# Give the first gate/up column block of the second half its own staging buffer in the gain/bias region, with split store semaphores and the last five w_down transform steps moved later

A Trainium2 kernel in raw Bass, reviewed for correctness before it was run.

## The reference

~~~python
import math
import jax, jax.numpy as jnp
from jax import lax
import numpy as np
D_MODEL = 1024
BATCH = 1
SEQ = 2048
DEPTH = 1
CHUNK = 64
N_META = 16
N_MIXERS = 3
POOL_WINDOWS = (2, 4, 8, 16)
N_POOL_GROUPS = len(POOL_WINDOWS)
POOL_GROUP = D_MODEL // N_POOL_GROUPS
N_HEADS = 8
HEAD_DIM = D_MODEL // N_HEADS
KV_LATENT = D_MODEL // 4
IDX_HEADS = 8
IDX_DIM = 64
TOPK_MAX = 256
Q_BLOCK = 128
CONV_WIDTH = 3
D_FF = -(-8 * D_MODEL // (3 * 256)) * 256
B_PROJ = D_MODEL + KV_LATENT + IDX_HEADS * IDX_DIM + IDX_DIM + IDX_HEADS
ALPHA = (2.0 * DEPTH) ** 0.25
BETA = (8.0 * DEPTH) ** -0.25
LN_EPS = 1e-5
kernel_name = "hybrid_pool_dsa_shortconv_deepnorm_trunk"
def _n_of_kind(kind):
    return (DEPTH - kind + N_MIXERS - 1) // N_MIXERS
def _chunk_ids(t):
    pos = jnp.arange(t)
    return jnp.where(pos < N_META, 0, 1 + (pos - N_META) // CHUNK)
def layer_norm(x, g, b):
    xf = x.astype(jnp.float32)
    mu = jnp.mean(xf, axis=-1, keepdims=True)
    var = jnp.mean(jnp.square(xf - mu), axis=-1, keepdims=True)
    y = (xf - mu) * lax.rsqrt(var + LN_EPS) * g.astype(jnp.float32) + b.astype(jnp.float32)
    return y.astype(x.dtype)
def swiglu_ffn(x, w_gu, w_down):
    gate, up = jnp.split(x @ w_gu, 2, axis=-1)
    return (jax.nn.silu(gate) * up) @ w_down
def pool_mixer(x, w_in, w_group, scale, w_out):
    b, t, _ = x.shape
    u = (x @ w_in).reshape(b, t, N_POOL_GROUPS, POOL_GROUP)
    cs = jnp.cumsum(u.astype(jnp.float32), axis=1)
    cs = jnp.pad(cs, ((0, 0), (1, 0), (0, 0), (0, 0)))
    hi = jnp.arange(t) + 1
    pooled = []
    for g, w in enumerate(POOL_WINDOWS):
        lo = jnp.maximum(hi - w, 0)
        win = cs[:, hi, g] - cs[:, lo, g]
        pooled.append(win / (hi - lo).astype(jnp.float32)[None, :, None])
    pooled = jnp.stack(pooled, axis=2).astype(x.dtype)
    y = jnp.einsum('btgc,gce->btge', pooled - u, w_group).reshape(b, t, D_MODEL)
    return (y * scale) @ w_out
def short_conv_mixer(x, w_in, conv_w, w_out):
    t = x.shape[1]
    bg, cg, hv = jnp.split(x @ w_in, 3, axis=-1)
    z = jnp.pad(cg * hv, ((0, 0), (CONV_WIDTH - 1, 0), (0, 0)))
    conv = sum(z[:, k:k + t] * conv_w[k] for k in range(CONV_WIDTH))
    return (bg * conv) @ w_out
def dsa_mixer(x, n_keys, w_in, w_uk, w_uv, w_out):
    b, t, _ = x.shape
    topk = min(TOPK_MAX, n_keys // 4)
    proj = x @ w_in
    o = 0
    q = proj[..., o:o + D_MODEL].reshape(b, t, N_HEADS, HEAD_DIM); o += D_MODEL
    c_kv = proj[..., o:o + KV_LATENT]; o += KV_LATENT
    q_idx = proj[..., o:o + IDX_HEADS * IDX_DIM].reshape(b, t, IDX_HEADS, IDX_DIM); o += IDX_HEADS * IDX_DIM
    k_idx = proj[..., o:o + IDX_DIM].astype(jnp.float32); o += IDX_DIM
    w_idx = proj[..., o:o + IDX_HEADS]
    nblk = -(-t // Q_BLOCK)
    tp = nblk * Q_BLOCK
    cid_all = _chunk_ids(tp)
    cid_k = cid_all[:t]
    def to_blocks(a):
        a = jnp.pad(a, [(0, 0), (0, tp - t)] + [(0, 0)] * (a.ndim - 2))
        return jnp.moveaxis(a.reshape(b, nblk, Q_BLOCK, *a.shape[2:]), 1, 0)
    def attend_block(args):
        qb, qib, wib, cq = args
        s = jnp.einsum('bqhd,bsd->bqhs', qib.astype(jnp.float32), k_idx)
        score = jnp.einsum('bqhs,bqh->bqs', jax.nn.relu(s), wib.astype(jnp.float32))
        allowed = cid_k[None, :] <= cq[:, None]
        score = jnp.where(allowed[None], score, -jnp.inf)
        top_val, top_idx = lax.top_k(score, topk)
        valid = top_val > -jnp.inf
        kv_sel = jax.vmap(lambda c, i: c[i])(c_kv, top_idx)
        q_lat = jnp.einsum('bqhd,hdl->bqhl', qb, w_uk)
        logits = jnp.einsum('bqhl,bqkl->bqhk', q_lat, kv_sel).astype(jnp.float32)
        logits = jnp.where(valid[:, :, None, :], logits * (HEAD_DIM ** -0.5), -jnp.inf)
        p = jax.nn.softmax(logits, axis=-1).astype(kv_sel.dtype)
        return jnp.einsum('bqhk,bqkl->bqhl', p, kv_sel)
    ctx = lax.map(attend_block, (to_blocks(q), to_blocks(q_idx), to_blocks(w_idx),
                                 cid_all.reshape(nblk, Q_BLOCK)))
    ctx = jnp.moveaxis(ctx, 0, 1).reshape(b, tp, N_HEADS, KV_LATENT)[:, :t]
    out = jnp.einsum('bthl,hld->bthd', ctx, w_uv).reshape(b, t, D_MODEL)
    return out @ w_out
def setup_inputs(seed: int = 0) -> dict:
    key = jax.random.key(seed)
    ks = iter(jax.random.split(key, 32))
    n_a, n_b, n_c = _n_of_kind(0), _n_of_kind(1), _n_of_kind(2)
    def nrm(shape, scale):
        return jax.random.normal(next(ks), shape, jnp.float32) * scale
    def near_one(shape):
        return 1.0 + nrm(shape, 0.02)
    d = D_MODEL
    return {
        "x": nrm((BATCH, SEQ, d), 1.0),
        "meta": nrm((N_META, d), 1.0),
        "a_w_in": nrm((n_a, d, d), d ** -0.5),
        "a_w_group": nrm((n_a, N_POOL_GROUPS, POOL_GROUP, POOL_GROUP), POOL_GROUP ** -0.5),
        "a_scale": near_one((n_a, d)),
        "a_w_out": nrm((n_a, d, d), BETA * d ** -0.5),
        "b_w_in": nrm((n_b, d, B_PROJ), d ** -0.5),
        "b_w_uk": nrm((n_b, N_HEADS, HEAD_DIM, KV_LATENT), HEAD_DIM ** -0.5),
        "b_w_uv": nrm((n_b, N_HEADS, KV_LATENT, HEAD_DIM), KV_LATENT ** -0.5),
        "b_w_out": nrm((n_b, d, d), BETA * d ** -0.5),
        "c_w_in": nrm((n_c, d, 3 * d), d ** -0.5),
        "c_conv": nrm((n_c, CONV_WIDTH, d), CONV_WIDTH ** -0.5),
        "c_w_out": nrm((n_c, d, d), BETA * d ** -0.5),
        "ln_mix_g": near_one((DEPTH, d)),
        "ln_mix_b": nrm((DEPTH, d), 0.02),
        "ffn_w_gu": nrm((DEPTH, d, 2 * D_FF), d ** -0.5),
        "ffn_w_down": nrm((DEPTH, D_FF, d), BETA * D_FF ** -0.5),
        "ln_ffn_g": near_one((DEPTH, d)),
        "ln_ffn_b": nrm((DEPTH, d), 0.02),
    }
def reference(x, meta, a_w_in, a_w_group, a_scale, a_w_out, b_w_in, b_w_uk, b_w_uv,
              b_w_out, c_w_in, c_conv, c_w_out, ln_mix_g, ln_mix_b, ffn_w_gu,
              ffn_w_down, ln_ffn_g, ln_ffn_b):
    b, seq, d = x.shape
    h = jnp.concatenate([jnp.broadcast_to(meta[None].astype(x.dtype), (b, N_META, d)), x], axis=1)
    for i in range(DEPTH):
        kind, j = i % N_MIXERS, i // N_MIXERS
        if kind == 0:
            m = pool_mixer(h, a_w_in[j], a_w_group[j], a_scale[j], a_w_out[j])
        elif kind == 1:
            m = dsa_mixer(h, seq, b_w_in[j], b_w_uk[j], b_w_uv[j], b_w_out[j])
        else:
            m = short_conv_mixer(h, c_w_in[j], c_conv[j], c_w_out[j])
        h = layer_norm(ALPHA * h + m, ln_mix_g[i], ln_mix_b[i])
        h = layer_norm(ALPHA * h + swiglu_ffn(h, ffn_w_gu[i], ffn_w_down[i]), ln_ffn_g[i], ln_ffn_b[i])
    return h[:, N_META:]
_drawn_inputs = setup_inputs
def setup_inputs(seed=0):
    import zlib
    import numpy as np
    out = dict(_drawn_inputs(seed))
    spreads = {}
    factors = {'meta': 8.0, 'a_scale': 6.832, 'ln_mix_b': 2.743, 'ln_ffn_g': 2.882, 'ln_ffn_b': 2.903}
    for name, (base, spread) in spreads.items():
        noise = np.random.default_rng([zlib.crc32(name.encode()), seed]).standard_normal(out[name].shape)
        drawn = base * np.exp(spread * noise) if base else spread * noise
        out[name] = __import__('jax').numpy.asarray(drawn.astype(out[name].dtype))
    for name, factor in factors.items():
        out[name] = (out[name] * factor).astype(out[name].dtype)
    return out
~~~

## The kernel before

This version passed the check below.

Parts that the change does not touch are left out, as marked.

~~~python
import functools
import math
from contextlib import ExitStack
import concourse.bass as bass
from concourse import mybir
F32 = mybir.dt.float32
F32R = mybir.dt.float32r
ALU = mybir.AluOpType
ACT = mybir.ActivationFunctionType
P = 128
TOK = 512
CW = 256
WINDOWS = (2, 4, 8, 16)
GROUPS = len(WINDOWS)
EPS = 1e-5
ALPHA = 2.0 ** 0.25
LO_AT = 32
H = max(WINDOWS)
KB = 1024
NP = 7
def trunk(nc, x, x_t, meta_t, w_in, w_group_t, scale, w_out, mix_g, mix_b, w_gu, w_down, ffn_g, ffn_b,
          out, fold_dram, h_dram, hf_dram, af_dram, wt_dram, a22_dram):
    SEQ, D = x.shape
    N_META = meta_t.shape[2]
    JF = w_gu.shape[0]
    KT = D // P
    BLOCKS = SEQ // TOK
    TT = TOK // P
    PAIRS = D // CW
    HALVES = D // TOK
    KC = KT // 2
    MIXC = KT // KC
    CHUNK = KT * CW
# ... lines 34 to 36 left out
    UNITS = 4 * JF
    HALF_UNITS = 2 * JF
    MT = SEQ // 2 // P
# ... lines 40 to 43 left out
    OUT_BANK = [[4, 5, 0, 1], [2, 3, 4, 5]]
    ADDS = HALVES * TT
# ... lines 46 to 48 left out
    with ExitStack() as ctx:
        def sb(name, shape, dt=F32):
            return ctx.enter_context(nc.sbuf_tensor(name, shape, dt))
        def sem(name):
            return ctx.enter_context(nc.semaphore(name))
# ... lines 54 to 64 left out
        raw = at("raw", X0, [P, 2, CHUNK])
        raw_first = at("raw_first", GB0, [P, CHUNK])
        stage = at("stage", G0, [P, 2, H + TOK])
        hist = at("hist", G0 + 5 * KB, [P, KT, H])
# ... lines 69 to 71 left out
        nat = at("nat", N0, [P, 2, D])
        gb = at("gb", GB0, [P, 2, D])
        meta_s = act_sb[:, KT + GROUPS].rearrange("p s t -> p (s t)").rearrange("p (k m) -> p k m", m=P)
        idle_rows = act_sb[:, KT + GROUPS + 1, 0, :]
# ... lines 76 to 80 left out
        FA_AT = (32, 48, 64, 80, 96, 0, 16)
        fa = [[at(f"fa{i}", R0 + FA_AT[i] * KB, [P, 2, TT, KC, P], F32R) for i in range(NP)]]
        fa.append([at("fb0", Z0, [P, 2, TT, KC, P], F32R)])
        fa[1] += [at(f"fb{i}", R0 + FA_AT[i - 1] * KB, [P, 2, TT, KC, P], F32R) for i in range(1, NP)]
        fs = [at(f"fs{n}", off, [P, TT, KC, P]) for n, off in enumerate((N0, V0, G0))]
        wf = at("wf", W0, [P, 8, 2, KC, P], F32R)
        wr = at("wr", X0, [P, 2, 4, KC * P])
        wt = at("wt", X0 + 16 * KB, [P, 3, KC * P])
        g = at("g", G0, [P, 4, TOK])
        up22 = at("up22", G0 + 8 * KB, [P, TOK])
        s5 = at("s5", G0 + 10 * KB, [P, TOK])
        sa = at("sa", R0 + FA_AT[-1] * KB, [P, 2, 2, TOK])
        sx = at("sx", R0 + (FA_AT[-1] + 8) * KB, [P, 2, 2, TOK])
        dt_raw = at("dt_raw", GB0, [P, 4, TOK // 2])
        dt_t = at("dt_t", GB0 + 4 * KB, [P, 4, TOK // 2])
        z0 = at("z0", R0, [P, MT, 2, TOK])
        z1 = at("z1", R0 + 96 * KB, [P, MT, 2, TOK])
        dw = at("dw", R0 + 32 * KB, [P, 16, 2, TOK], F32R)
        DA_AT = (X0, X0 + 11 * KB, R0 + 128 * KB)
        da = [at(f"da{n}", DA_AT[n], [P, 2, JF, P], F32R) for n in range(3)]
        dwr = at("dwr", N0, [P, 2, 2, TOK])
        dar = at("dar", V0, [P, 2, JF, P])
        hs = at("hs", Z0, [P, 2, D])
        ident = sb("ident", [P, P])
        scale_sb = sb("scale_sb", [P, KT])
        stats = sb("stats", [P, 2 * MT, HALVES, 6])
        mv = sb("mv", [P, 2 * MT, 2])
        var_eps = sb("var_eps", [P, 2 * MT])
        rstd = sb("rstd", [P, 2 * MT])
        minus_half = sb("minus_half", [P, TT])
        acc = ctx.enter_context(nc.psum_tensor("acc", [P, 6, TOK], F32))
        turn = ctx.enter_context(nc.psum_tensor("turn", [P, 2, TOK], F32))
# ... lines 113 to 122 left out
        fold_stored = [sem("fold_stored0"), sem("fold_stored1")]
        rows_stored = [sem(f"rows_stored{j}") for j in range(TT)]
        h0_landed = [sem(f"h0_landed{n}") for n in range(4)]
        tf_landed = sem("tf_landed")
        tf_stored = sem("tf_stored")
        pair_landed = sem("pair_landed")
        st_stored = [sem("st_stored0"), sem("st_stored1")]
        ss_stored = sem("ss_stored")
        a22_stored = sem("a22_stored")
        a22_landed = sem("a22_landed")
        fs_landed = [sem(f"fs_landed{n}") for n in range(3)]
        wr_landed = [sem("wr_landed0"), sem("wr_landed1")]
        a_stored = [sem("a_stored0"), sem("a_stored1")]
        sa_landed = sem("sa_landed")
        s_stored = sem("s_stored")
        dwr_landed = [sem("dwr_landed0"), sem("dwr_landed1")]
        dar_landed = [sem("dar_landed0"), sem("dar_landed1")]
        hz_landed = [sem(f"hz_landed{m}") for m in range(MT)]
        hs_landed = [sem("hs_landed0"), sem("hs_landed1")]
        out_stored = sem("out_stored")
        ident_zero = sem("ident_zero")
        ident_ready = sem("ident_ready")
        half_ready = sem("half_ready")
        group_hi_ready = sem("group_hi_ready")
        group_lo_ready = sem("group_lo_ready")
# ... lines 148 to 209 left out
        WOUT_PIECES = [[(e, slice(n * TOK, (n + 1) * TOK)) for e in range(2) for n in range(HALVES)]]
# ... lines 211 to 213 left out
        GROUP_PIECE = [slice(0, TOK), slice(TOK, 2 * TOK), slice(2 * TOK, GROUPS * TOK)]
        GROUP_TILES = [slice(KT, KT + 1), slice(KT + 1, KT + 2), slice(KT + 2, KT + GROUPS)]
# ... lines 216 to 228 left out
        LAST = BLOCKS - 1
        MIX_END = c_mix(LAST, PAIRS - 1) + 1
        ALL_ADDS = BLOCKS * ADDS
# ... lines 232 to 240 left out
        HF_OF = (0, 3, 4, 1, 5, 6, 2)
# ... lines 242 to 246 left out
        FS_SLOT = (0, 1, 0, 1, 0, 1, 2, 0, 1, 0, 1, 0, 1, 0)
# ... lines 248 to 252 left out
            return ss_mix if pi < 4 else ss_gu
        def w_source(n, i):
            r = wr[:, n % 2]
            return (r[:, 1], wt[:, 0], wt[:, 1], r[:, 0], r[:, 2], r[:, 3], wt[:, 2])[i]
        W_MADE = (0, 1, 3, 0, 2, 0, 4)
        TURN0 = 5
        FORM_HI = {(0, 0): NP - 1, (HALF_UNITS - 4, 3): NP, (HALF_UNITS - 2, 3): NP + 1}
        FORM_HI.update({(HALF_UNITS - 1, place): NP + q for place, q in ((1, 2), (3, 3), (5, 4), (6, 5))})
        FORM_LO = dict(FORM_HI)
        FORM_HI.update({(HALF_UNITS, 2): NP + 6})
        FORM_LO.update({(HALF_UNITS, 3): NP + 6})
        TF_STEPS = 2 * JF
        TF_UNITS = tuple(range(3, HALF_UNITS - 2)) + tuple(range(HALF_UNITS + 2, HALF_UNITS + 7))
        TF_STEP = {n: step for step, n in enumerate(TF_UNITS)}
        assert len(TF_UNITS) == TF_STEPS
        def pair_forms(pi):
            return hf_dram[pi // TT].rearrange("f j p n -> j p f n")[pi % TT]
        def turned_in(n):
            step, at_ = (n - TURN0) // 3, (n - TURN0) % 3
            return (TT + step, 2 * at_) if n >= TURN0 and step < TT and at_ < 2 else (None, None)
        TAKES = (1, 1, 1, 1, 1, 2, 1)
        def taken_by(t, m):
            return sum(TAKES[:t]) * MT + TAKES[t] * (m + 1)
        def down_bank(k):
            return acc[:, k % 8, :] if k % 8 < 6 else turn[:, k % 8 - 6, :]
        DP = (0, 2, 4, 6, 8, 10)
        DSTEPS = NP * MT
        LATE = 5
        UP_LAST = UNITS - 1
        @block.sync
        def _(sp):
            def load_chunk(c, slot, src):
                if c == c_in(0, 1):
                    sp.wait_ge(wout_lo_ready, wout_before(GROUPS))
                elif c > c_in(0, 1):
                    sp.wait_ge(w_lo_ready, after_fold(c - 2))
                src = src.rearrange("p a b -> p (a b)")
                sp.dma_start(raw_of(c, slot)[:, 0:src.shape[1]], src).then_inc(raw_landed[slot], 16)
            def load_wout(grp):
                if grp >= 2:
# ... lines 293 to 311 left out
            def store_fold(grp):
                sp.wait_ge(fold_a_staged, grp + 1)
                sp.wait_ge(fold_b_staged, grp + 1)
                for ct in range(2):
                    k = 2 * (GROUPS - 1 - grp) + ct
                    dst = fold_dram.rearrange("(n c) p k t -> c k p n t", n=HALVES)[k // KC, k % KC]
                    src = fold_st[:, grp, ct, :].rearrange("p (n t) -> p n t", n=HALVES)
                    sp.dma_start(dst, src).then_inc(fold_stored[grp % 2], 16)
            def load_group(n):
                cols = GROUP_PIECE[n]
                sp.dma_start(group_sb[:, cols], w_group_t[:, cols]).then_inc(group_landed[n], 16)
            def w_down_cols(w, step):
                half = slice(step % 2 * (TOK // 2), (step % 2 + 1) * (TOK // 2))
                return w[:, :, step // 2, half].rearrange("b p n -> p b n")
            def load_tform(step):
                if step:
                    sp.wait_ge(tf_made, 4 * step)
                else:
                    sp.wait_ge(ln_applied, BLOCKS * TT)
                sp.dma_start(dt_raw[:], w_down_cols(w_down, step)).then_inc(tf_landed, 16)
            def store_tform(step):
                sp.wait_ge(tf_made, 4 * (step + 1))
                sp.dma_start(w_down_cols(wt_dram, step), dt_t[:]).then_inc(tf_stored, 16)
            def load_h0(j):
                sp.wait_ge(rows_stored[j], 16)
                sp.dma_start(h0[:, j, :], h_rows[:, j, :]).then_inc(h0_landed[j], 16)
            def load_pair(pi):
                half, j = pi // TT, pi % TT
                if pi == TT:
                    sp.wait_ge(fa_lo, NP)
                    for row in range(TT):
                        sp.wait_ge(rows_stored[row], BLOCKS * 16)
# ... lines 344 to 364 left out
            def load_a22():
                sp.wait_ge(a22_stored, 16)
                sp.wait_ge(prod_done, NP * (HALF_UNITS - 1) + NP - 1)
                sp.dma_start(f32(fa[1][NP - 1]).rearrange("p s j k t -> p (s j k t)"), a22_dram).then_inc(a22_landed, 16)
            def load_unit(n):
# ... lines 370 to 378 left out
            def load_sa(j):
                if j == 0:
                    for n in range(2):
                        sp.wait_ge(a_stored[n], 16 * JF)
                    sp.wait_ge(prod_done, NP * HALF_UNITS)
                else:
                    sp.wait_ge(s_stored, 64 * j)
# ... lines 386 to 388 left out
            def store_s(j):
                sp.wait_ge(s_made, 4 * j + 4)
                for t, src in ((3, sx[:, 0]), (5, sx[:, 1]), (2, sa[:, 0]), (4, sa[:, 1])):
                    sp.dma_start(af_dram[t, :, :, j, :].rearrange("m p t -> p m t"),
                                 src.rearrange("p h t -> p (h t)").rearrange("p (m t) -> p m t", t=P)
                                 ).then_inc(s_stored, 16)
            def load_dw(t, q):
# ... lines 396 to 398 left out
                if w >= 2:
                    sp.wait_ge(dw_lo, (w - 1) // len(DP) * JF + (DP[(w - 1) % len(DP)]))
                n = min(2, JF - DP[q])
                blk = (1, 0, None, None, 3, None, None)[t]
                if blk is None:
                    sp.wait_ge(tf_stored, 16 * TF_STEPS)
                src = w_down[blk] if blk is not None else wt_dram[{2: 2, 3: 0, 5: 1, 6: 3}[t]]
                sp.dma_start(dwr[:, w % 2, 0:n, :], src[:, DP[q]:DP[q] + n, :]).then_inc(dwr_landed[w % 2], 16)
            def load_da(k):
                if k >= 2:
# ... lines 409 to 527 left out
            for n in range(UNITS):
# ... lines 529 to 542 left out
                if n in TF_STEP:
                    load_tform(TF_STEP[n])
                if n == TF_UNITS[-1] + 3:
                    sp.wait_ge(tf_stored, 16 * TF_STEPS)
                    for q, v in enumerate((ffn_g, ffn_b)):
                        sp.dma_start(gb[:, q, :], v.partition_broadcast(P)).then_inc(gb_landed, 16)
                if turned_in(n + 1)[1] == 0:
                    load_pair(turned_in(n + 1)[0])
                if n == TURN0 + 3 * TT:
                    load_form(NP)
                    load_form(NP + 1)
                if n == HALF_UNITS - 3:
                    store_a22()
                    load_form(NP + 2)
                if n == HALF_UNITS - 1:
                    load_form(NP + 3)
                    load_form(NP + 4)
# ... lines 560 to 562 left out
                if n == UP_LAST - 3:
                    load_dw(0, 0)
                    load_dw(0, 1)
                    load_da(0)
                    load_da(1)
            for q in range(2, len(DP)):
                load_dw(0, q)
            load_da(2)
            load_hz(0)
            load_hz(1)
            for k in range(DSTEPS):
                t, m = k // MT, k % MT
                if k + 3 == 2 * MT:
                    sp.wait_ge(s_stored, 64 * JF)
                    sp.wait_ge(a_stored[0], 16 * JF)
                    sp.wait_ge(a_stored[1], 32 * JF)
                if k + 3 < DSTEPS:
                    load_da(k + 3)
                if k == 2:
                    store_s(JF - 1)
                if k < 2:
                    load_hz(k + 2)
                elif 3 <= k < 7:
                    load_hz(k + 1)
                if t + 1 < NP:
                    for q in {1: (0, 1), 4: (2,), 6: (3,), 7: (4, 5)}.get(m, ()):
                        load_dw(t + 1, q)
                if t == 2 and m >= MT - 2:
# ... lines 591 to 601 left out
            sp.wait_ge(out_stored, (2 * MT + 1) * 16)
        @block.gpsimd
        def _(pool):
            def sub(out_, a, b):
                return nc.gpsimd.tensor_tensor(out_, a, b, ALU.subtract)
            def rstd_of(s):
                pool.wait_ge(var_ready, s + 1)
                nc.gpsimd.tensor_tensor(rstd[:, 0:TT], var_eps[:, 0:TT], minus_half[:], ALU.pow).then_inc(rstd_ready, 1)
            def tform(step):
                pool.wait_ge(tf_landed, 16 * (step + 1))
                if step:
                    pool.wait_ge(tf_stored, 16 * step)
                b21, b11, b12, b22 = (dt_raw[:, n] for n in range(4))
                sub(dt_t[:, 0], b12, b11).then_inc(tf_made, 1)
                sub(dt_t[:, 1], b22, b12).then_inc(tf_made, 1)
                pool.wait_ge(tf_made, 4 * step + 1)
                sub(dt_t[:, 2], b22, dt_t[:, 0]).then_inc(tf_made, 1)
                pool.wait_ge(tf_made, 4 * step + 3)
                sub(dt_t[:, 3], b21, dt_t[:, 2]).then_inc(tf_made, 1)
            def pair_sums(pi):
                st, ss = st_of(pi), ss_of(pi)
# ... lines 623 to 625 left out
                a21, a11, a12, a22 = (st[:, n] for n in range(4))
                nc.gpsimd.tensor_tensor(ss[:, 0], a21, a22, ALU.add).then_inc(ss_made, 1)
                sub(ss[:, 2], a11, a21).then_inc(ss_made, 1)
                pool.wait_ge(ss_made, 4 * pi + 1)
                sub(ss[:, 1], ss[:, 0], a11).then_inc(ss_made, 1)
                pool.wait_ge(ss_made, 4 * pi + 3)
                sub(ss[:, 3], a12, ss[:, 1]).then_inc(ss_made, 1)
                pool.wait_ge(ss_made, 4 * pi + 4)
                nc.gpsimd.dma_start(pair_forms(pi)[:, 3:NP, :], ss.rearrange("p f k t -> p f (k t)")
                                    ).then_inc(ss_stored, 16)
            def unit_t123(n):
                b21, b11, b12, b22 = (wr[:, n % 2, q] for q in range(4))
                pool.wait_ge(wr_landed[n % 2], 16 * (n // 2 + 1))
                if n:
                    pool.wait_ge(wf_lo, NP * (n - 1) + 2)
                sub(wt[:, 0], b12, b11).then_inc(wt_made, 1)
                pool.wait_ge(wt_made, 4 * n + 1)
                sub(b12, b22, b12).then_inc(wt_made, 1)
                if n:
                    pool.wait_ge(wf_lo, NP * (n - 1) + 3)
                sub(wt[:, 1], b22, wt[:, 0]).then_inc(wt_made, 1)
            def unit_t4(n):
                if n:
                    pool.wait_ge(wf_lo, NP * n)
                pool.wait_ge(wt_made, 4 * n + 3)
                sub(wt[:, 2], wr[:, n % 2, 0], wt[:, 1]).then_inc(wt_made, 1)
            def up22_times_gate(jj):
                pool.wait_ge(c22_made, 2 * jj + 2)
                pool.wait_ge(gate_done, 4 * jj + 2)
                nc.gpsimd.tensor_tensor(g[:, 3, :], g[:, 3, :], up22[:], ALU.mult).then_inc(up22_done, 1)
            def s_forms(j):
                jj = JF + j
                pool.wait_ge(up_done, 3 * jj + 3)
                pool.wait_ge(up22_done, jj + 1)
                pool.wait_ge(sa_landed, 32 * (j + 1))
                if j:
                    pool.wait_ge(s_stored, 64 * j)
                nc.gpsimd.tensor_tensor(sx[:, 0], g[:, 0:2, :], g[:, 2:4, :], ALU.add).then_inc(s_made, 1)
                sub(sx[:, 1], sa[:, 0], g[:, 0:2, :]).then_inc(s_made, 1)
                pool.wait_ge(s_made, 4 * j + 2)
                sub(sa[:, 0], sx[:, 0], sa[:, 0]).then_inc(s_made, 1)
                pool.wait_ge(s_made, 4 * j + 3)
                sub(sa[:, 1], sa[:, 1], sa[:, 0]).then_inc(s_made, 1)
            nc.gpsimd.memset(f32(idle_rows), 0.0).then_inc(idle_zero, 1)
            nc.gpsimd.memset(ident[:], 0.0).then_inc(ident_zero, 1)
            pool.wait_ge(ident_zero, 1)
            nc.gpsimd.affine_select(out=ident[:], in_=ident[:], compare_op=ALU.not_equal, fill=1.0, base=0,
                                    pattern=[[-1, P]], channel_multiplier=1).then_inc(ident_ready, 1)
            nc.gpsimd.memset(minus_half[:], -0.5).then_inc(half_ready, 1)
            pool.wait_ge(half_ready, 1)
            rstd_of(0)
# ... lines 677 to 685 left out
            for n in range(UNITS):
                half, jj = n // HALF_UNITS, n // 2
                if n % 2 == 0 and jj - 1 >= JF:
                    s_forms(jj - 1 - JF)
# ... lines 690 to 700 left out
            for m in range(MT):
                pool.wait_ge(taken, taken_by(3, m))
                pool.wait_ge(h12_scaled, m + 1)
                nc.gpsimd.tensor_tensor(z0[:, m, 1, :], z0[:, m, 1, :], z1[:, m, 1, :], ALU.add).then_inc(h12_added, 1)
                pool.wait_ge(h2_scaled, m + 1)
                pool.wait_ge(h12_added, m + 1)
                zz = z1[:, m].rearrange("p h t -> p (h t)")
                nc.gpsimd.tensor_tensor(zz, zz, hs[:, m % 2], ALU.add).then_inc(h2_added, 1)
            for r in range(2 * MT):
                pool.wait_ge(var_ready, BLOCKS + r + 1)
# ... lines 711 to 713 left out
        def _(pe):
            PARTS = ((0, 1), (0, 0), (1, 0))
# ... lines 716 to 856 left out
            def product(n, i):
# ... lines 858 to 866 left out
                if i == 0 and n >= 2:
                    if n % 2 == 0:
                        pe.wait_ge(gate_done, 4 * (n // 2 - 1) + 1)
                    else:
                        pe.wait_ge(up_done, 3 * (n // 2 - 1) + 1)
                elif i == 0:
                    pe.wait_ge(added, ALL_ADDS - TT if n == 0 else ALL_ADDS)
# ... lines 874 to 897 left out
            for k in range(DSTEPS):
# ... lines 899 to 904 left out
                elif m == 3:
                    pe.wait_ge(up_done, 3 * 2 * JF)
                elif m == 0:
                    pe.wait_ge(gate_done, 4 * 2 * JF)
                elif m == 6:
                    pe.wait_ge(s5_taken, UNITS)
# ... lines 911 to 928 left out
        def _(act):
# ... lines 930 to 1008 left out
            def form_hi(q):
# ... lines 1010 to 1013 left out
                elif half and q > NP:
                    act.wait_ge(prod_done, NP * (HALF_UNITS - 1) + i)
                elif half:
                    for m in range(2):
# ... lines 1018 to 1084 left out
                        form_hi(4)
                    elif i == 3:
                        for q in range(4):
                            unit_hi(0, q)
                        form_hi(5)
            for b in range(BLOCKS):
                mixer_block(b)
            for q in range(4, NP):
                unit_hi(0, q)
            def gate_out(jj, q, src):
                if q == 0 and jj == 0:
                    act.wait_ge(fa_lo, NP)
                if q == 0 and jj:
                    if jj - 1 < JF:
                        act.wait_ge(a_stored[0], 16 * jj)
                    else:
                        act.wait_ge(s_made, 4 * (jj - 1 - JF) + 2)
                nc.scalar.activation(g[:, q, :], src, ACT.Silu).then_inc(gate_done, 1)
            def store_a(jj):
                act.wait_ge(up_done, 3 * jj + 3)
                if jj < JF:
                    nc.scalar.dma_start(af_dram[0, :, :, jj, :].rearrange("m p t -> p m t"),
                                        g[:, 0:2, :].rearrange("p a t -> p (a t)").rearrange("p (m t) -> p m t", t=P)
                                        ).then_inc(a_stored[0], 16)
                act.wait_ge(up22_done, jj + 1)
                nc.scalar.dma_start(af_dram[1 if jj < JF else 6, :, :, jj % JF, :].rearrange("m p t -> p m t"),
                                    g[:, 2:4, :].rearrange("p a t -> p (a t)").rearrange("p (m t) -> p m t", t=P)
                                    ).then_inc(a_stored[1], 16)
            def act_form_hi(k):
                act.wait_ge(dar_landed[k % 2], 16 * (k // 2 + 1))
                if k < 2:
                    act.wait_ge(wf_lo, NP * UNITS)
                elif k == 2:
                    act.wait_ge(prod_done, NP * UNITS)
                else:
                    act.wait_ge(down_done, k - 2)
                nc.scalar.copy(da[k % 3][:, 0], dar[:, k % 2]).then_inc(da_hi, 1)
            def down_w_hi(v):
                w = v // JF * len(DP) + v % JF // 2
                act.wait_ge(dwr_landed[w % 2], 16 * (w // 2 + 1))
                dw_slot_free(act, v)
# ... lines 1126 to 1129 left out
            for n in range(UNITS):
# ... lines 1131 to 1134 left out
                if n and not gate:
                    act.wait_ge(prod_done, NP * n)
                    gate_out(jj, 1, bank(n - 1, 1))
                act.wait_ge(prod_done, NP * n + 1)
                if n >= 2:
                    if gate:
                        act.wait_ge(gate_done, 4 * jj)
                    else:
                        act.wait_ge(up_done, 3 * jj)
                nc.scalar.copy(bank(n, 1), bank(n, 0)).then_inc(b_seeded, 1)
                if n and gate:
# ... lines 1146 to 1168 left out
                if gate:
                    gate_out(jj, 0, bank(n, 0))
                if nxt:
                    new_form(n, 4)
                    unit_hi(n + 1, 4)
                else:
                    for v in range(4, 8):
                        down_w_hi(v)
                    act_form_hi(1)
                if turned_in(n)[0] is not None:
                    take_turn(turned_in(n)[0], turned_in(n)[1] + 1)
                if gate:
                    act.wait_ge(c22_made, n + 1)
                    gate_out(jj, 3, g[:, 3, :])
                if nxt:
                    new_form(n, 5)
                    unit_hi(n + 1, 5)
                else:
                    for v in range(8, JF):
                        down_w_hi(v)
                act.wait_ge(prod_done, NP * n + 6)
                if gate:
                    gate_out(jj, 2, bank(n, 2))
                if nxt:
                    new_form(n, 6)
                    unit_hi(n + 1, 6)
# ... lines 1195 to 1215 left out
        def _(dve):
# ... lines 1217 to 1224 left out
            LINKS = [1 + int(math.log2(w)) if w > 2 else 1 for w in reversed(WINDOWS)]
            LINKS_BLOCK = sum(LINKS)
            def pool(b, i):
# ... lines 1228 to 1249 left out
                nc.vector.scalar_tensor_tensor(out=sums[1][:, :, H:], in0=stage[:, :, H:], scalar=-float(w),
                                               in1=cur[:, :, H:], op0=ALU.mult, op1=ALU.add).then_inc(d_ready, 1)
            def d_lo(b, i):
                dve.wait_ge(d_hi_ready, b * PAIRS + (i + 1))
                nc.vector.scalar_tensor_tensor(out=act_sb[:, 2 * i:2 * i + 2, 1, :], in0=sums[1][:, :, H:],
                                               scalar=1.0 / WINDOWS[GROUPS - 1 - i],
                                               in1=f32(act_sb[:, 2 * i:2 * i + 2, 0, :]),
                                               op0=ALU.mult, op1=ALU.subtract).then_inc(d_lo_ready, 1)
            def add_rows(s, half, tiles, c):
                cols = slice(half * TOK, (half + 1) * TOK)
                for j in tiles:
# ... lines 1261 to 1266 left out
                    nc.vector.scalar_tensor_tensor(out=z[:, j, cols], in0=z[:, j, cols], scalar=ALPHA,
                                                   in1=acc[:, OUT_BANK[half][j], :],
                                                   op0=ALU.mult, op1=ALU.add).then_inc(added, 1)
                dve.wait_ge(added, s * ADDS + (half * TT + tiles[-1] + 1))
                for j in tiles:
# ... lines 1272 to 1274 left out
            def aggregate(s):
                for j in range(TT):
                    nc.vector.bn_aggr(mv[:, j, :], stats[:, j].rearrange("p a b -> p (a b)")).then_inc(aggr_done, 1)
                dve.wait_ge(aggr_done, s * TT + TT)
                nc.vector.tensor_scalar(var_eps[:, 0:TT], mv[:, 0:TT, 1], EPS, None, ALU.add).then_inc(var_ready, 1)
            def apply(s, j):
                if s == 0 and j == 0:
                    dve.wait_ge(gb_landed, 32)
                nc.vector.scalar_tensor_tensor(out=z[:, j, :], in0=z[:, j, :], scalar=mv[:, j, 0:1], in1=gb[:, 0, :],
                                               op0=ALU.subtract, op1=ALU.mult).then_inc(centered, 1)
                if j == 0:
                    dve.wait_ge(rstd_ready, s + 1)
                dve.wait_ge(centered, s * TT + (j + 1))
                nc.vector.scalar_tensor_tensor(out=z[:, j, :], in0=z[:, j, :], scalar=rstd[:, j:j + 1], in1=gb[:, 1, :],
                                               op0=ALU.mult, op1=ALU.add).then_inc(ln_applied, 1)
            def group_lo(n):
                dve.wait_ge(group_hi_ready, n + 1)
# ... lines 1292 to 1295 left out
            def wout_lo(grp):
                for n, (e, part) in enumerate(WOUT_PIECES[grp]):
                    dve.wait_ge(wout_hi_ready, wout_before(grp) + n + 1)
                    cols = slice(e * D + part.start, e * D + part.stop)
                    nc.vector.scalar_tensor_tensor(out=split[:, grp % 2, 1, cols], in0=raw[:, grp % 2, cols],
                                                   scalar=scale_sb[:, 2 * grp + e:2 * grp + e + 1],
                                                   in1=f32(split[:, grp % 2, 0, cols]),
                                                   op0=ALU.mult, op1=ALU.subtract).then_inc(wout_lo_ready, 1)
            def stage_fold(grp):
                dve.wait_ge(chunk_done, grp + 1)
# ... lines 1306 to 1387 left out
                        form_lo(4)
                    elif i == 3:
                        for q in range(4):
                            unit_lo(0, q)
                        form_lo(5)
                add_rows(b, 1, list(range(TT - 1)), None)
            for b in range(BLOCKS):
                mixer_block(b)
            add_rows(LAST, 1, [TT - 1], c_mix(LAST, PAIRS - 1))
            unit_lo(0, 4)
            def up_out(jj, q, src):
                dve.wait_ge(gate_done, 4 * jj + 4)
                nc.vector.tensor_tensor(g[:, q, :], g[:, q, :], src, ALU.mult).then_inc(up_done, 1)
            def act_form_lo(k):
                dve.wait_ge(da_hi, k + 1)
                nc.vector.tensor_tensor(da[k % 3][:, 1], dar[:, k % 2], f32(da[k % 3][:, 0]), ALU.subtract
                                        ).then_inc(da_lo, 1)
            def down_w_lo(v):
                dve.wait_ge(dw_hi, v + 1)
                w = v // JF * len(DP) + v % JF // 2
                nc.vector.tensor_tensor(dw[:, v % 16, 1, :], dwr[:, w % 2, v % JF % 2, :], f32(dw[:, v % 16, 0, :]),
                                        ALU.subtract).then_inc(dw_lo, 1)
            def new_form(n, place):
                if (n, place) in FORM_LO:
                    form_lo(FORM_LO[n, place])
            for n in range(UNITS):
# ... lines 1414 to 1427 left out
                if n >= 2 and gate:
                    dve.wait_ge(gate_done, 4 * jj)
                nc.vector.tensor_tensor(bank(n, 2), s5[:], bank(n, 1), ALU.add).then_inc(c_seeded, 1)
                if n == 0:
                    unit_lo(0, 5)
# ... lines 1433 to 1440 left out
                        down_w_lo(v)
                if not gate:
                    dve.wait_ge(prod_done, NP * n + 4)
                    up_out(jj, 0, bank(n, 0))
                if n in (1, 2):
                    apply(LAST, 2 * (n - 1))
                if nxt:
                    new_form(n, 4)
                dve.wait_ge(prod_done, NP * n + 5)
                if gate:
                    if jj == 0:
                        dve.wait_ge(fa_lo, NP)
                    if jj:
                        dve.wait_ge(a_stored[1], 16 * jj)
                    if jj - 1 >= JF:
                        dve.wait_ge(s_made, 4 * (jj - 1 - JF) + 2)
                    dst = g[:, 3, :]
                else:
                    if jj:
                        dve.wait_ge(up22_done, jj)
                    dst = up22[:]
                nc.vector.tensor_tensor(dst, s5[:], bank(n, 1), ALU.add).then_inc(c22_made, 1)
                if n == 0:
                    for q in range(4):
                        unit_lo(1, q)
                    stats_are_done(LAST)
                    aggregate(LAST)
                if nxt:
                    unit_lo(n + 1, 4)
# ... lines 1470 to 1490 left out
            def take(k):
                t, m = k // MT, k % MT
                dve.wait_ge(down_done, k + 1)
                if t == 0:
                    dve.wait_ge(hz_landed[m], 16)
                    nc.vector.scalar_tensor_tensor(out=z0[:, m, 0, :], in0=z0[:, m, 0, :], scalar=ALPHA, in1=down_bank(k),
                                                   op0=ALU.mult, op1=ALU.add).then_inc(taken, 1)
                    return
                src, dst = ((None, None), (z0[:, m, 0], z0[:, m, 0]), (z1[:, m, 0], z1[:, m, 0]),
# ... lines 1500 to 1506 left out
                if t == 5:
                    dve.wait_ge(h2_added, m + 1)
                nc.vector.tensor_tensor(dst, src, down_bank(k), ALU.add).then_inc(taken, 1)
                if t == 5:
                    nc.vector.tensor_tensor(z1[:, m, 1], z1[:, m, 1], down_bank(k), ALU.add).then_inc(taken, 1)
            ROWS0 = BLOCKS * ADDS
            def half_stats(r, h, zz):
                nc.vector.bn_stats(stats[:, r, h, :], zz[:, h, :]).then_inc(stats_done, 1)
            def row_stats(r, zz):
# ... lines 1516 to 1520 left out
                dve.wait_ge(aggr_done, BLOCKS * TT + r + 1)
                nc.vector.tensor_scalar(var_eps[:, r:r + 1], mv[:, r, 1:2], EPS, None, ALU.add).then_inc(var_ready, 1)
            def row_apply(r, zz):
                zz = zz.rearrange("p h t -> p (h t)")
                nc.vector.scalar_tensor_tensor(out=zz, in0=zz, scalar=mv[:, r, 0:1], in1=gb[:, 0, :],
                                               op0=ALU.subtract, op1=ALU.mult).then_inc(centered, 1)
                dve.wait_ge(rstd_ready, BLOCKS + r + 1)
                dve.wait_ge(centered, BLOCKS * TT + r + 1)
                nc.vector.scalar_tensor_tensor(out=zz, in0=zz, scalar=rstd[:, r:r + 1], in1=gb[:, 1, :],
                                               op0=ALU.mult, op1=ALU.add).then_inc(ln_applied, 1)
            def finish_row(t, m):
                r = m if t == 4 else MT + m
# ... lines 1533 to 1562 left out
            nc.vector.scalar_tensor_tensor(out=last.rearrange("p h t -> p (h t)"), in0=last.rearrange("p h t -> p (h t)"),
                                           scalar=mv[:, 2 * MT - 1, 0:1], in1=gb[:, 0, :],
                                           op0=ALU.subtract, op1=ALU.mult).then_inc(centered, 1)
            dve.wait_ge(rstd_ready, BLOCKS + 2 * MT)
            dve.wait_ge(centered, BLOCKS * TT + 2 * MT)
            for h in range(2):
                nc.vector.scalar_tensor_tensor(out=last[:, h], in0=last[:, h], scalar=rstd[:, 2 * MT - 1:2 * MT],
                                               in1=gb[:, 1, h * TOK:(h + 1) * TOK],
                                               op0=ALU.mult, op1=ALU.add).then_inc(ln_applied, 1)
def kernel(**inputs):
    import numpy as np
# ... lines 1574 to 1602 left out
    args = [nc.dram_tensor(n, a.shape, mb.dt.from_np(a.dtype), kind="ExternalInput").ap() for n, a in arrays.items()]
    args.append(nc.dram_tensor("out", (seq, d), f32, kind="ExternalOutput").ap())
    args.append(nc.dram_tensor("fold_dram", (GROUPS, P, kt // 2, TOK), f32, kind="Internal").ap())
    args.append(nc.dram_tensor("h_dram", (seq, d), f32, kind="Internal").ap())
    args.append(nc.dram_tensor("hf_dram", (2, NP, TOK // P, P, kt // 2 * P), f32, kind="Internal").ap())
    args.append(nc.dram_tensor("af_dram", (NP, seq // 2 // P, P, jf, P), f32, kind="Internal").ap())
    args.append(nc.dram_tensor("wt_dram", (4, P, jf, d // 2), f32, kind="Internal").ap())
    args.append(nc.dram_tensor("a22_dram", (P, 2 * TOK * kt // 2), f32, kind="Internal").ap())
# ... lines 1611 to 1614 left out
~~~

## The change

The first block of the second half (`jj == JF`) should not have to wait until the last first-half block in `g` has been stored. It gets `g_first`, an alias of the 8 KB at `GB0` that the w_down transform staging (`dt_raw`, `dt_t`) leaves idle after its first 17 steps. The remaining five transform steps start two units later, once `g_first` has been consumed. The gate/up stores are split over `a_stored[1]`, `g_first_stored` and `a_stored[2]`, so that stores now free to overlap never share a count.

~~~diff
--- before.py
+++ after.py
@@ -92,8 +92,9 @@
         sa = at("sa", R0 + FA_AT[-1] * KB, [P, 2, 2, TOK])
         sx = at("sx", R0 + (FA_AT[-1] + 8) * KB, [P, 2, 2, TOK])
         dt_raw = at("dt_raw", GB0, [P, 4, TOK // 2])
         dt_t = at("dt_t", GB0 + 4 * KB, [P, 4, TOK // 2])
+        g_first = at("g_first", GB0, [P, 4, TOK])
         z0 = at("z0", R0, [P, MT, 2, TOK])
         z1 = at("z1", R0 + 96 * KB, [P, MT, 2, TOK])
         dw = at("dw", R0 + 32 * KB, [P, 16, 2, TOK], F32R)
         DA_AT = (X0, X0 + 11 * KB, R0 + 128 * KB)
@@ -131,9 +132,10 @@
         a22_stored = sem("a22_stored")
         a22_landed = sem("a22_landed")
         fs_landed = [sem(f"fs_landed{n}") for n in range(3)]
         wr_landed = [sem("wr_landed0"), sem("wr_landed1")]
-        a_stored = [sem("a_stored0"), sem("a_stored1")]
+        a_stored = [sem("a_stored0"), sem("a_stored1"), sem("a_stored2")]
+        g_first_stored = sem("g_first_stored")
         sa_landed = sem("sa_landed")
         s_stored = sem("s_stored")
         dwr_landed = [sem("dwr_landed0"), sem("dwr_landed1")]
         dar_landed = [sem("dar_landed0"), sem("dar_landed1")]
@@ -261,11 +263,14 @@
         FORM_LO = dict(FORM_HI)
         FORM_HI.update({(HALF_UNITS, 2): NP + 6})
         FORM_LO.update({(HALF_UNITS, 3): NP + 6})
         TF_STEPS = 2 * JF
-        TF_UNITS = tuple(range(3, HALF_UNITS - 2)) + tuple(range(HALF_UNITS + 2, HALF_UNITS + 7))
+        TF_FIRST = tuple(range(3, HALF_UNITS - 2))
+        TF_UNITS = TF_FIRST + tuple(range(HALF_UNITS + 4, HALF_UNITS + 9))
         TF_STEP = {n: step for step, n in enumerate(TF_UNITS)}
         assert len(TF_UNITS) == TF_STEPS
+        def g_of(jj):
+            return g_first if jj == JF else g
         def pair_forms(pi):
             return hf_dram[pi // TT].rearrange("f j p n -> j p f n")[pi % TT]
         def turned_in(n):
             step, at_ = (n - TURN0) // 3, (n - TURN0) % 3
@@ -327,8 +332,11 @@
                 if step:
                     sp.wait_ge(tf_made, 4 * step)
                 else:
                     sp.wait_ge(ln_applied, BLOCKS * TT)
+                if step == len(TF_FIRST):
+                    sp.wait_ge(g_first_stored, 16)
+                    sp.wait_ge(s_made, 4)
                 sp.dma_start(dt_raw[:], w_down_cols(w_down, step)).then_inc(tf_landed, 16)
             def store_tform(step):
                 sp.wait_ge(tf_made, 4 * (step + 1))
                 sp.dma_start(w_down_cols(wt_dram, step), dt_t[:]).then_inc(tf_stored, 16)
@@ -574,9 +582,11 @@
                 t, m = k // MT, k % MT
                 if k + 3 == 2 * MT:
                     sp.wait_ge(s_stored, 64 * JF)
                     sp.wait_ge(a_stored[0], 16 * JF)
-                    sp.wait_ge(a_stored[1], 32 * JF)
+                    sp.wait_ge(a_stored[1], 16 * JF)
+                    sp.wait_ge(a_stored[2], 16 * (JF - 1))
+                    sp.wait_ge(g_first_stored, 16)
                 if k + 3 < DSTEPS:
                     load_da(k + 3)
                 if k == 2:
                     store_s(JF - 1)
@@ -651,18 +661,18 @@
                 sub(wt[:, 2], wr[:, n % 2, 0], wt[:, 1]).then_inc(wt_made, 1)
             def up22_times_gate(jj):
                 pool.wait_ge(c22_made, 2 * jj + 2)
                 pool.wait_ge(gate_done, 4 * jj + 2)
-                nc.gpsimd.tensor_tensor(g[:, 3, :], g[:, 3, :], up22[:], ALU.mult).then_inc(up22_done, 1)
+                nc.gpsimd.tensor_tensor(g_of(jj)[:, 3, :], g_of(jj)[:, 3, :], up22[:], ALU.mult).then_inc(up22_done, 1)
             def s_forms(j):
                 jj = JF + j
                 pool.wait_ge(up_done, 3 * jj + 3)
                 pool.wait_ge(up22_done, jj + 1)
                 pool.wait_ge(sa_landed, 32 * (j + 1))
                 if j:
                     pool.wait_ge(s_stored, 64 * j)
-                nc.gpsimd.tensor_tensor(sx[:, 0], g[:, 0:2, :], g[:, 2:4, :], ALU.add).then_inc(s_made, 1)
-                sub(sx[:, 1], sa[:, 0], g[:, 0:2, :]).then_inc(s_made, 1)
+                nc.gpsimd.tensor_tensor(sx[:, 0], g_of(jj)[:, 0:2, :], g_of(jj)[:, 2:4, :], ALU.add).then_inc(s_made, 1)
+                sub(sx[:, 1], sa[:, 0], g_of(jj)[:, 0:2, :]).then_inc(s_made, 1)
                 pool.wait_ge(s_made, 4 * j + 2)
                 sub(sa[:, 0], sx[:, 0], sa[:, 0]).then_inc(s_made, 1)
                 pool.wait_ge(s_made, 4 * j + 3)
                 sub(sa[:, 1], sa[:, 1], sa[:, 0]).then_inc(s_made, 1)
@@ -1093,24 +1103,26 @@
                 unit_hi(0, q)
             def gate_out(jj, q, src):
                 if q == 0 and jj == 0:
                     act.wait_ge(fa_lo, NP)
-                if q == 0 and jj:
-                    if jj - 1 < JF:
-                        act.wait_ge(a_stored[0], 16 * jj)
+                if q == 0 and jj == JF:
+                    act.wait_ge(tf_stored, 16 * len(TF_FIRST))
+                elif q == 0 and jj:
+                    if jj <= JF + 1:
+                        act.wait_ge(a_stored[0], 16 * min(jj, JF))
                     else:
                         act.wait_ge(s_made, 4 * (jj - 1 - JF) + 2)
-                nc.scalar.activation(g[:, q, :], src, ACT.Silu).then_inc(gate_done, 1)
+                nc.scalar.activation(g_of(jj)[:, q, :], src, ACT.Silu).then_inc(gate_done, 1)
             def store_a(jj):
                 act.wait_ge(up_done, 3 * jj + 3)
                 if jj < JF:
                     nc.scalar.dma_start(af_dram[0, :, :, jj, :].rearrange("m p t -> p m t"),
-                                        g[:, 0:2, :].rearrange("p a t -> p (a t)").rearrange("p (m t) -> p m t", t=P)
+                                        g_of(jj)[:, 0:2, :].rearrange("p a t -> p (a t)").rearrange("p (m t) -> p m t", t=P)
                                         ).then_inc(a_stored[0], 16)
                 act.wait_ge(up22_done, jj + 1)
                 nc.scalar.dma_start(af_dram[1 if jj < JF else 6, :, :, jj % JF, :].rearrange("m p t -> p m t"),
-                                    g[:, 2:4, :].rearrange("p a t -> p (a t)").rearrange("p (m t) -> p m t", t=P)
-                                    ).then_inc(a_stored[1], 16)
+                                    g_of(jj)[:, 2:4, :].rearrange("p a t -> p (a t)").rearrange("p (m t) -> p m t", t=P)
+                                    ).then_inc(g_first_stored if jj == JF else a_stored[2 if jj > JF else 1], 16)
             def act_form_hi(k):
                 act.wait_ge(dar_landed[k % 2], 16 * (k // 2 + 1))
                 if k < 2:
                     act.wait_ge(wf_lo, NP * UNITS)
@@ -1178,9 +1190,9 @@
                 if turned_in(n)[0] is not None:
                     take_turn(turned_in(n)[0], turned_in(n)[1] + 1)
                 if gate:
                     act.wait_ge(c22_made, n + 1)
-                    gate_out(jj, 3, g[:, 3, :])
+                    gate_out(jj, 3, g_of(jj)[:, 3, :])
                 if nxt:
                     new_form(n, 5)
                     unit_hi(n + 1, 5)
                 else:
@@ -1396,9 +1408,9 @@
             add_rows(LAST, 1, [TT - 1], c_mix(LAST, PAIRS - 1))
             unit_lo(0, 4)
             def up_out(jj, q, src):
                 dve.wait_ge(gate_done, 4 * jj + 4)
-                nc.vector.tensor_tensor(g[:, q, :], g[:, q, :], src, ALU.mult).then_inc(up_done, 1)
+                nc.vector.tensor_tensor(g_of(jj)[:, q, :], g_of(jj)[:, q, :], src, ALU.mult).then_inc(up_done, 1)
             def act_form_lo(k):
                 dve.wait_ge(da_hi, k + 1)
                 nc.vector.tensor_tensor(da[k % 3][:, 1], dar[:, k % 2], f32(da[k % 3][:, 0]), ALU.subtract
                                         ).then_inc(da_lo, 1)
@@ -1449,13 +1461,17 @@
                 dve.wait_ge(prod_done, NP * n + 5)
                 if gate:
                     if jj == 0:
                         dve.wait_ge(fa_lo, NP)
-                    if jj:
-                        dve.wait_ge(a_stored[1], 16 * jj)
-                    if jj - 1 >= JF:
+                    if jj == JF:
+                        dve.wait_ge(tf_stored, 16 * len(TF_FIRST))
+                    elif jj > JF + 1:
+                        dve.wait_ge(a_stored[2], 16 * (jj - JF - 1))
+                    elif jj:
+                        dve.wait_ge(a_stored[1], 16 * min(jj, JF))
+                    if jj - 1 > JF:
                         dve.wait_ge(s_made, 4 * (jj - 1 - JF) + 2)
-                    dst = g[:, 3, :]
+                    dst = g_of(jj)[:, 3, :]
                 else:
                     if jj:
                         dve.wait_ge(up22_done, jj)
                     dst = up22[:]
~~~

## The check

The check is the build for the chip, then a run in the instruction-level simulator with its race detector on. The run must end, and the outputs must be finite and agree with the reference within bounds. The ways it can end:

A. it passes
B. a data race: two accesses to the same memory (SBUF, PSUM or DRAM) that nothing orders, a PSUM bank conflict among them
C. a semaphore race: a wait that different increments can meet, or an increment or clear that is not ordered with a wait and can change what the wait sees
D. deadlock or hang: instructions wait on each other for ever, whether the build finds the cycle, the simulator stops, or the run times out
E. NaN or inf turns up in an output or on the way
F. wrong values: finite, but they differ from the reference by more than the check allows
G. a read of memory that was never written or still holds another tile's data, or an access out of bounds
H. the build refuses the kernel: no space, an operand or instruction that the hardware rules do not allow, or a check of the builder such as low-precision accumulation
I. the chip stops the program with an error

## The review, before the run

Numbers used: `D_FF` = 2816 and `JF` = 11, so `UNITS` = 44, `HALF_UNITS` = 22 and `NP` = 7. Block `jj` = 11 is units 22 and 23.

**The alias at GB0.** `g_first` is 4 x 512 x 4 B = 8 KB. `dt_raw` lies exactly on `g_first[:, 0:2]` and `dt_t` on `g_first[:, 2:4]`.
- Entry: ACT waits `tf_stored, 16 * len(TF_FIRST)` = 272 before `gate_out(11, 0)`, and DVE waits the same before writing `g_first[:, 3]`.
- Each `store_tform` waits `tf_made, 4 * (step + 1)`. So 272 means pool has finished reading `dt_raw` and the DMA has finished reading `dt_t` for steps 0 to 16.
- Step 17 cannot start earlier, so 272 is the exact total at that point.
- The q = 1, 2 and 3 writes follow in ACT order; q = 3 also follows `c22_made`.

**Exit from the alias.** `load_tform(17)` waits `g_first_stored, 16` and `s_made, 4`.
- `s_made` 4 means all four ops of `s_forms(0)` are done. That call waited for `up_done` 36 and `up22_done` 12, so every ACT, DVE and pool write is behind it.
- The only DMA reading `g_first` is the `af_dram[6]` store, and `g_first_stored` covers it.
- Pool writes `dt_t` only after `tf_landed`, so it inherits both waits.
- `gb` is reloaded at unit 30 + 3 = 33, after `tf_stored` 352. Mixer use of `gb` ends before step 0, which waits `ln_applied`.

**Reuse of `g` by jj = 12.** The previous user is now jj = 10.
- ACT waits `a_stored[0]` at 16 * min(12, 11) = 176, the full count including `store_a(10)`.
- DVE waits `a_stored[1]` at 176.
- `s_forms(0)` reads `g_first`, so no `s_made` wait is needed. ACT's q = 2 write comes after `c22_made`, so the DVE wait covers it.

**jj = 13 to 21.** ACT and DVE wait `s_made` 4 * (jj - 12) + 2, which is 6 at jj = 13, past the reads by `s_forms(1)`. DVE waits `a_stored[2]` at 16 * (jj - 12): 16 at jj = 13 for `store_a(12)`, and 144 at jj = 21 for nine stores.

**Totals.** `a_stored[0]` and `a_stored[1]` end at 176 each, `g_first_stored` at 16, and `a_stored[2]` at 160 from jj = 12 to 21. The waits before the t = 2 `load_da` ask for exactly these. `load_sa(0)` still waits both first-half counts at 176. Each new count has at most one store in flight at a wait, since the next store depends on a write that followed the wait.

**Deadlock.** This deserves the least trust, because some SP and pool trip code is not shown.
- ACT's wait at unit 22 needs `store_tform(16)`, whose load is at SP trip 19. Its store should come within three trips, given the `TF_UNITS[-1] + 3` barrier.
- SP's waits on the way, such as `a22`, forms, `load_sa(0)` and weight loads, appear to need only units up to 21, or `store_a(10)`. ACT should issue that store ahead of `gate_out(11, 0)`, as the old wait on `a_stored[0]` at 176 required.
- A cycle would need SP to wait on unit 23's weights before that store. Two `wr` slots make this unlikely.
- `load_tform(17)` at SP trip 26 needs `s_forms(0)` at the top of pool trip 24 and `store_a(11)`. Neither depends on later transform steps.
- Moving the steps by two units shifts them by one whole `jj`. Their relation to `s_forms`, `load_sa` and `store_s` matches steps that already ran at units 26 to 28.

**Schedule size.** 17 + 5 = 22 = `TF_STEPS`, so the assert holds. Unit 30 is well before the down phase, which waits for all of `tf_stored` before reading `wt_dram`.

**Other points.** Every visible use of `g` now goes through `g_of(jj)`: activation, c22, `up_out`, up22, `s_forms` and `store_a`. Shapes and dtype match, no arithmetic changes, PSUM seeding and bank waits are untouched, and every `g_first` plane is written before it is read. Two more semaphores should fit.

A 87%, B 4%, C 2%, D 4%, E 0.5%, F 1%, G 0.5%, H 0.5%, I 0.5%.

Forecast: A

## The result

The version passed the check. It also gave the right result on a Trainium2 chip.

## An earlier try

An earlier version of this change failed with a semaphore race:

~~~text
SemaphoreRace: Activation (I-11516) increments semaphore 148:a_stored1 from 176 to 192 and is not ordered after SP (I-488)'s wait for it >= 176, which can be met by Activation (I-11437) (incremented it to 176) and also by this update: on hardware the wait may pass after either.
~~~

From that version to this one:

~~~diff
--- before.py
+++ after.py
@@ -127,19 +127,20 @@
         tf_landed = sem("tf_landed")
         tf_stored = sem("tf_stored")
         pair_landed = sem("pair_landed")
         st_stored = [sem("st_stored0"), sem("st_stored1")]
         ss_stored = sem("ss_stored")
         a22_stored = sem("a22_stored")
         a22_landed = sem("a22_landed")
         fs_landed = [sem(f"fs_landed{n}") for n in range(3)]
         wr_landed = [sem("wr_landed0"), sem("wr_landed1")]
-        a_stored = [sem("a_stored0"), sem("a_stored1")]
+        a_stored = [sem("a_stored0"), sem("a_stored1"), sem("a_stored2")]
+        g_first_stored = sem("g_first_stored")
         sa_landed = sem("sa_landed")
         s_stored = sem("s_stored")
         dwr_landed = [sem("dwr_landed0"), sem("dwr_landed1")]
         dar_landed = [sem("dar_landed0"), sem("dar_landed1")]
         hz_landed = [sem(f"hz_landed{m}") for m in range(MT)]
         hs_landed = [sem("hs_landed0"), sem("hs_landed1")]
         out_stored = sem("out_stored")
         ident_zero = sem("ident_zero")
         ident_ready = sem("ident_ready")
@@ -327,19 +328,19 @@
             def w_down_cols(w, step):
                 half = slice(step % 2 * (TOK // 2), (step % 2 + 1) * (TOK // 2))
                 return w[:, :, step // 2, half].rearrange("b p n -> p b n")
             def load_tform(step):
                 if step:
                     sp.wait_ge(tf_made, 4 * step)
                 else:
                     sp.wait_ge(ln_applied, BLOCKS * TT)
                 if step == len(TF_FIRST):
-                    sp.wait_ge(a_stored[1], 16 * (JF + 1))
+                    sp.wait_ge(g_first_stored, 16)
                     sp.wait_ge(s_made, 4)
                 sp.dma_start(dt_raw[:], w_down_cols(w_down, step)).then_inc(tf_landed, 16)
             def store_tform(step):
                 sp.wait_ge(tf_made, 4 * (step + 1))
                 sp.dma_start(w_down_cols(wt_dram, step), dt_t[:]).then_inc(tf_stored, 16)
             def load_h0(j):
                 sp.wait_ge(rows_stored[j], 16)
                 sp.dma_start(h0[:, j, :], h_rows[:, j, :]).then_inc(h0_landed[j], 16)
             def load_pair(pi):
@@ -576,19 +577,21 @@
                 load_dw(0, q)
             load_da(2)
             load_hz(0)
             load_hz(1)
             for k in range(DSTEPS):
                 t, m = k // MT, k % MT
                 if k + 3 == 2 * MT:
                     sp.wait_ge(s_stored, 64 * JF)
                     sp.wait_ge(a_stored[0], 16 * JF)
-                    sp.wait_ge(a_stored[1], 32 * JF)
+                    sp.wait_ge(a_stored[1], 16 * JF)
+                    sp.wait_ge(a_stored[2], 16 * (JF - 1))
+                    sp.wait_ge(g_first_stored, 16)
                 if k + 3 < DSTEPS:
                     load_da(k + 3)
                 if k == 2:
                     store_s(JF - 1)
                 if k < 2:
                     load_hz(k + 2)
                 elif 3 <= k < 7:
                     load_hz(k + 1)
                 if t + 1 < NP:
@@ -1112,19 +1115,19 @@
             def store_a(jj):
                 act.wait_ge(up_done, 3 * jj + 3)
                 if jj < JF:
                     nc.scalar.dma_start(af_dram[0, :, :, jj, :].rearrange("m p t -> p m t"),
                                         g_of(jj)[:, 0:2, :].rearrange("p a t -> p (a t)").rearrange("p (m t) -> p m t", t=P)
                                         ).then_inc(a_stored[0], 16)
                 act.wait_ge(up22_done, jj + 1)
                 nc.scalar.dma_start(af_dram[1 if jj < JF else 6, :, :, jj % JF, :].rearrange("m p t -> p m t"),
                                     g_of(jj)[:, 2:4, :].rearrange("p a t -> p (a t)").rearrange("p (m t) -> p m t", t=P)
-                                    ).then_inc(a_stored[1], 16)
+                                    ).then_inc(g_first_stored if jj == JF else a_stored[2 if jj > JF else 1], 16)
             def act_form_hi(k):
                 act.wait_ge(dar_landed[k % 2], 16 * (k // 2 + 1))
                 if k < 2:
                     act.wait_ge(wf_lo, NP * UNITS)
                 elif k == 2:
                     act.wait_ge(prod_done, NP * UNITS)
                 else:
                     act.wait_ge(down_done, k - 2)
                 nc.scalar.copy(da[k % 3][:, 0], dar[:, k % 2]).then_inc(da_hi, 1)
@@ -1455,20 +1458,22 @@
                     apply(LAST, 2 * (n - 1))
                 if nxt:
                     new_form(n, 4)
                 dve.wait_ge(prod_done, NP * n + 5)
                 if gate:
                     if jj == 0:
                         dve.wait_ge(fa_lo, NP)
                     if jj == JF:
                         dve.wait_ge(tf_stored, 16 * len(TF_FIRST))
+                    elif jj > JF + 1:
+                        dve.wait_ge(a_stored[2], 16 * (jj - JF - 1))
                     elif jj:
-                        dve.wait_ge(a_stored[1], 16 * (JF if jj == JF + 1 else jj))
+                        dve.wait_ge(a_stored[1], 16 * min(jj, JF))
                     if jj - 1 > JF:
                         dve.wait_ge(s_made, 4 * (jj - 1 - JF) + 2)
                     dst = g_of(jj)[:, 3, :]
                 else:
                     if jj:
                         dve.wait_ge(up22_done, jj)
                     dst = up22[:]
                 nc.vector.tensor_tensor(dst, s5[:], bank(n, 1), ALU.add).then_inc(c22_made, 1)
                 if n == 0:
~~~

## Which parts matter

Each of these was run through the same check:

- the change without its part at lines 578 to 655 (from `sp.wait_ge(a_stored[1], 32 * JF)`) of the kernel before: failed with a data race ("RaceCondition: Single-core race (core 0) / WRITE(g_90) without proper synchronization with prior op READ(g_90) that updates a_stored1 to 176, but this WRITE only waited on a_stored1 >= 160. The prior op is SDMA packets on HWDGE queue of Activation (qActDynamicHW) engines 0,1,2,3,4,5,6,7,8,9,10,11,12,13,14,15 (#29 on engine 0). / Prior Instruction I-11437 : ACT DMACopy wait:S[up22_done]>=11 out=[dt.float32@af_dram_set+1443072:[[1408, 128], [180224, 8], [1, 128]]] in=[dt.float32@g_90_set+1024:[[2048, 128], [128, 8], [1, 128]]] queue=qActDynamicHW mode=Copy")
- the change without its part at lines 663 to 1102 (from `nc.gpsimd.tensor_tensor(sx[:, 0], g[:, 0:2, :], g[:, 2:4, :], ALU.add)`) of the kernel before: failed with a data race ("RaceCondition: Single-core race (core 0) / WRITE(g_90) without proper synchronization with prior op READ(g_90) that updates a_stored1 to 176, but this WRITE only waited on a_stored1 >= 160. The prior op is SDMA packets on HWDGE queue of Activation (qActDynamicHW) engines 0,1,2,3,4,5,6,7,8,9,10,11,12,13,14,15 (#29 on engine 0). / Prior Instruction I-11439 : ACT DMACopy wait:S[up22_done]>=11 out=[dt.float32@af_dram_set+1443072:[[1408, 128], [180224, 8], [1, 128]]] in=[dt.float32@g_90_set+1024:[[2048, 128], [128, 8], [1, 128]]] queue=qActDynamicHW mode=Copy")

## Why

**Separate counts for overlapping stores.** This is the place the earlier try decides. There `store_a(11)` raised `a_stored[1]` from 176 to 192. SP's wait for 176 could be met by block 10's store (I-11437) or by that update. Of the SP waits shown, only `sp.wait_ge(a_stored[n], 16 * JF)` in `load_sa(0)` asks for 176 there.

Before the change, DVE waited `a_stored[1]` at 16 * 11 = 176 before writing `g[:, 3]` of block 11. That write feeds c22, the gate, `up22_done` and so `store_a(11)`; the two stores could not overlap. With `g_first` that dependence is gone, by design, and a shared count no longer tells the stores apart. The Trainium skill's page "DMA: Bandwidth & Descriptors" says that a later DMA's early completions can fill an earlier one's count.

The passing version sends block 11 to `g_first_stored` and later blocks to `a_stored[2]`. `a_stored[1]` then ends at exactly 176, so only its eleven stores can meet the wait. In `a_stored[2]` the next store follows DVE's wait `16 * (jj - JF - 1)` through the write of `g[:, 3]`. Whether block 11 could have shared a count with the later blocks was not run.

**Every writer of block 11 must use `g_first`.** DVE no longer waits for 176 at jj = 11, so nothing makes that block's writes to planes 2 and 3 of `g` wait for block 10's store.
- Lines 578 to 655 left out: `up22_times_gate(11)` again writes `g[:, 3]`. The run failed with a race on `g` against a store that updates `a_stored1` to 176, where the writer had waited only for 160. The destination offset 1443072 equals 1 * 8 * 128 * 1408 + 10 * 128, so that store is block 10's of `g[:, 2:4]`.
- Lines 663 to 1102 left out: `gate_out` again writes `g` at jj = 11, planes 2 and 3 included. The run failed on the same store with the same 160.

The messages do not name the writing instruction; these are the writers that the reverted lines put back.

**Entry to the alias.** `dt_raw` lies on planes 0 and 1 of `g_first`, `dt_t` on planes 2 and 3. ACT before plane 0 and DVE before plane 3 wait `tf_stored` at 16 * 17 = 272. Each store waits `tf_made`, and each transform waits for the previous store, so 272 means pool and both DMAs are finished with steps 0 to 16. A wait one step short would not itself cover the last store's read of `dt_t` (not run).

**Exit from the alias.** `load_tform(17)` waits `g_first_stored, 16` and `s_made, 4`. The store is the only DMA that reads `g_first`. All four ops of `s_forms(0)` imply `up_done` 36 and `up22_done` 12. `s_made, 4` covers the reads of planes 0 and 1 by `s_forms(0)`, which the load overwrites, and `g_first_stored, 16` covers the store's read of planes 2 and 3, which pool overwrites through `dt_t`.

**Block 12 in `g`.** Its predecessor in `g` is block 10. `min(jj, JF)` gives 176 on both `a_stored[0]` and `a_stored[1]`, block 10's full count. Written as `16 * jj`, both waits would ask for 192, which neither count ever reaches: a hang (not run).

**Final waits.** `a_stored[1]` can no longer reach `32 * JF` = 352. The tail now asks for 176, 160 and 16, the three exact totals. The first left-out run also restored the old wait, but the race was reported first, so a hang there is not shown.

**Not settled.** Only the pass and the run on a chip show that the SP, ACT and pool orders inside left-out lines form no cycle, and no run isolates the two-unit shift of `TF_UNITS`.

## On a chip

Little is open here, since the version also gave the right result on a Trainium2 chip, though nothing shown says over how many runs. A simulator pass leaves open DMA timing that differs from run to run; the Trainium skill's page "DMA: Bandwidth & Descriptors" reports stale data on trn2 when two DMAs in flight shared a semaphore, and by the code the split counts avoid that pattern for the gate/up stores.

## The review in hindsight

The forecast of A was right. The step that decided it was the check that "Each new count has at most one store in flight at a wait, since the next store depends on a write that followed the wait", with the totals 176, 176, 16 and 160 matched against the final waits. That is the property the earlier try lacked, when block 11's store still went to `a_stored[1]`. The review also checked that "Every visible use of `g` now goes through `g_of(jj)`", and both runs with a part left out failed with a race on `g`, which the reverted lines write directly again.

The deadlock part was weaker: it says "should come" about the store of step 16 and "unlikely" about a cycle through the weight loads, and it chose deadlock as the least trusted place. The lines that would settle it are left out, so the hedge was fair. The earlier try and the left-out runs failed as a semaphore race and data races, so the counts and the choice of buffer for block 11 are where faults were seen.

## What to carry to other kernels

When a new buffer removes a wait between two DMA stores, look for every semaphore that both stores increment: the removed wait may also have been what kept their counts apart. Give stores that can now overlap separate semaphores, and recompute each wait and each final total from the trips that increment it. When one trip of a loop moves to another buffer, every writer and reader of that trip must move with it, because the old buffer may no longer have that trip's waits or hold its data.
